# A change to a kernel

A Trainium2 kernel in raw Bass. Each change is traced through the code before it is run; then its result is given, and at the end why.

## The inputs

From the reference program:

~~~python
D_MODEL = 1024
BATCH = 1
SEQ = 256
DEPTH = 1
D_FF = 2816
PLE_DIM = 256
HG_HEADS = 4
HG_KDIM = 128
HG_VDIM = 128
HG_FDIM = HG_HEADS * HG_KDIM
HG_WIDTH = HG_HEADS * HG_VDIM
CHUNK = 64
MLA_HEADS = 4
Q_LORA = 256
KV_LORA = 128
NOPE_DIM = 128
ROPE_DIM = 64
V_DIM = 128
QK_DIM = NOPE_DIM + ROPE_DIM
MLA_WIDTH = MLA_HEADS * V_DIM
QBLOCK = 128
ROPE_THETA = 10000.0
MIX_WIDTH = HG_WIDTH + MLA_WIDTH
IN_SIZES = (HG_FDIM, HG_FDIM, HG_WIDTH, HG_WIDTH, Q_LORA, KV_LORA, ROPE_DIM)
IN_WIDTH = sum(IN_SIZES)
EPS = 1e-6
POOL_GROUPS = 4
POOL_WINDOWS = (2, 4, 8, 16)
POOL_GROUP_W = 128
POOL_W = POOL_GROUPS * POOL_GROUP_W
POOL_OUT_GROUP_W = D_MODEL // POOL_GROUPS
ATTN_HEADS = 16
HEAD_DIM = 64
ATTN_W = ATTN_HEADS * HEAD_DIM
Q_BLOCK = 128
N_BRANCH = 2
IN_W = POOL_W + 3 * ATTN_W + ATTN_HEADS + N_BRANCH * D_MODEL
PEER_HEADS = 8
N_KEYS = 128
N_EXPERTS = N_KEYS * N_KEYS
PEER_HALF = 128
PEER_KEY_DIM = 2 * PEER_HALF
PEER_TOPK = 16
TOK_CHUNK = 128
N_MOD = 6
def setup_inputs(seed=0):
    out = dict(first_inputs(seed))
    for name, value in second_inputs(seed + 1).items():
        if name != "x":
            out[name + "_2"] = value
    return out
def setup_inputs(seed=0):
    import zlib
    import numpy as np
    out = dict(_drawn_inputs(seed))
    spreads = {}
    factors = {'ln_ffn1': 4.16,
     'ln_mix': 2.889,
     'hg_out_norm': 4.942,
     'q_a_norm': 8.0,
     'kv_a_norm': 7.815,
     'ln_ffn2': 5.098,
     'ln_ple': 64.0,
     'norm1_g_2': 4.739,
     'pool_scale_2': 6.008,
     'norm2_g_2': 31.832,
     'final_g_2': 7.905}
    for name, (base, spread) in spreads.items():
        noise = np.random.default_rng([zlib.crc32(name.encode()), seed]).standard_normal(out[name].shape)
        drawn = base * np.exp(spread * noise) if base else spread * noise
        out[name] = __import__('jax').numpy.asarray(drawn.astype(out[name].dtype))
    for name, factor in factors.items():
        out[name] = (out[name] * factor).astype(out[name].dtype)
    return out
~~~

## The kernel

This version passes the check below. Parts that the changes do not touch are left out, as marked.

~~~python
from contextlib import ExitStack
import numpy as np
import concourse.bass as bass
from concourse import mybir
P = 128
T = 256
TB = T // P
D = 1024
C = D // P
FF = 2816
FC = FF // P
FB = FF // T
HH = 4
ROPE = 64
QK = 128 + ROPE
AH = 16
AD = 64
PH = 8
NK = 128
TK = 16
EPS = 1e-6
SLOT = C * T
TILE = SLOT // 2
RAW = 2
TILES = 4
BANKS = 4
# ... lines 27 to 30 left out
SLOTS = 16
GROUP = 4
GROUPS = TK // GROUP
FEW = 4
# ... lines 35 to 41 stand in the diff
I32 = mybir.dt.int32
U32 = mybir.dt.uint32
ALU = mybir.AluOpType
# ... lines 45 to 48 left out
S_IN = S_DOWN1 + C
N_IN = 10
S_OUT = S_IN + N_IN
S_FFN2 = S_OUT + 4
S_DOWN2 = S_FFN2 + 2 * FB
S_PLE = S_DOWN2 + C
S_IN2 = S_PLE + 4
N_IN2 = 22
S_OUT2 = S_IN2 + N_IN2
S_PQ = S_OUT2 + 4
S_END = S_PQ + PH
DOWN_SLOTS = C * FC // (2 * C)
def weight_slot(n):
    return n + (DOWN_SLOTS - C) * ((n >= S_IN) + (n >= S_PLE))
W_END = weight_slot(S_END)
def tiles_after(n):
    for first in (S_DOWN1, S_DOWN2):
        if first <= n < first + C:
            return 2 * weight_slot(first) + -(-FC * (n - first + 1) // C)
    return 2 * weight_slot(n) + 2
def on_vector(tile):
# ... lines 70 to 78 stand in the diff
    mine = on_vector(tile)
    return "low_dve" if mine else "low_pool", sum(on_vector(t) == mine for t in range(tile + 1))
# ... lines 81 to 86 stand in the diff
        out[name] = (at, at + width)
        at += width
    return out, at
VEC, N_VEC = columns([("ffn1", C), ("mix", C), ("ffn2", C), ("ple", C), ("final1", C), ("norm1", C),
                      ("norm2", C), ("pool_scale", C), ("hg_norm", HH), ("q_a", 2), ("kv_a", 1),
                      ("lb", 2 * HH), ("c", C), ("b_mod", 6 * C), ("b_f", 1)])
CON, N_CON = columns([("ident", P), ("swap", ROPE), ("causal", 2 * P), ("iota", TK), ("inv_freq", 1),
# ... lines 94 to 112 left out
def program(nc, a, out):
    with ExitStack() as ctx:
        sems = {}
        def S(name):
            if name not in sems:
                sems[name] = ctx.enter_context(nc.semaphore(name))
            return sems[name]
        def sb(name, shape, dt=F32):
            return ctx.enter_context(nc.sbuf_tensor(name, shape, dt))
        ps = ctx.enter_context(nc.psum_tensor("ps", [P, 8, 512], F32))
        ring = sb("ring", [P, RAW, SLOT])
# ... lines 124 to 126 left out
        keys = sb("keys", [P, 2 * PH, P])
        with nc.sbuf_tensor("rows_l", [P, 2 * D], F32) as rows_l:
# ... lines 129 to 132 left out
        sq = sb("sq", [P, C, T])
        ones = sb("ones", [P, P])
        zeros = sb("zeros", [P, P])
        pT = sb("pT", [P, 2, T])
        eps = sb("eps", [P, 2])
        mod = sb("mod", [P, 6 * C])
        coef = sb("coef", [P, 4 * C])
        silu = sb("silu", [P, 2, T])
        lb = sb("lb", [P, 8, HH])
        sin = sb("sin", [ROPE, T])
        with nc.sbuf_tensor("rows_s", [P, 2 * D], F32) as rows_s:
# ... lines 144 to 147 left out
        rstd = sb("rstd", [P, 2, T])
        rinv = sb("rinv", [P, 2 * TB])
        with nc.sbuf_tensor("rows_w", [P, 4, 2 * D], F32) as rows_w:
# ... lines 151 to 156 stand in the diff
            pass
        gh = sb("gh", [P, FC, T], F32R)
# ... lines 159 to 166 left out
        def heads(ap, n):
            return ap.rearrange("p (h t) -> p h t", h=n)
        def V(name, j=0, n=1):
            lo = VEC[name][0] + j
            return vec[:, lo:lo + n]
        def K(name, rows=P):
            lo, hi = CON[name]
            return con[0:rows, lo:hi]
        ident = K("ident")
# ... lines 176 to 215 left out
        qT = heads(e["qT"], 4)
        h2 = e["h2"].rearrange("p (b n) -> p b n", b=TB)
        gtrow, fgrow = small[:, PH * 512:PH * 512 + D], e["qT"]
        gtb = inv_count[:, :, :].rearrange("p g t -> p (g t)").rearrange("p (c t) -> p c t", c=C)
        rows_a = heads(e["rows"], 6)
        out_rows = h[:, :, :].rearrange("p c t -> p (c t)").rearrange("p (b n) -> p b n", b=TB)
        scores = small[:, 0:PH * 512].rearrange("p (h b n) -> p h b n", h=PH, b=TB)
        squares = scores[:, 0:4, 0, :]
        def pair(r):
            return ps[:, r, :].rearrange("p (t n) -> p t n", t=2)
        def prob_columns(pr, i):
            hd = i % 4
# ... lines 228 to 248 stand in the diff
        def unit(j):
            few = e["few"][:, j % FEW * 96:(j % FEW + 1) * 96]
            return {"expo": few[:, 0:16], "total": few[:, 16:17], "less": few[:, 17:18], "inv": few[:, 18:19],
                    "dots": few[:, 32:48], "act": few[:, 48:64], "w": few[:, 64:80], "index": few[:, 80:96].bitcast(U32),
# ... lines 253 to 260 left out
        def _(sp):
            def row(src, at):
                return src[at, :, :] if isinstance(at, int) else src[bass.ds(at, 1), :, :].rearrange("a p n -> p (a n)")
            def load(slot, turn=0):
                r, src = slot % RAW, row(a["w"], turn + slot)
                if slot >= RAW:
                    for t in range(2):
                        name, n = low_part(2 * (slot - RAW) + t)
                        sp.wait_ge(S(name), turn + n)
                        if not isinstance(turn, int):
                            sp.sem_inc(S("sp_waited"), 1)
                sp.dma_start(ring[:, r, :], src).then_inc(S(f"landed{r}"), 16)
            def load_mod(j, turn=0):
                r, src = j % MOD_RING, row(a["wmod"], turn + j)
                if j >= MOD_RING or not isinstance(turn, int):
                    sp.wait_ge(S("mod_summed"), turn + (j - MOD_RING + 1))
                sp.dma_start(wm[:, r, :, :].rearrange("p k n -> p (k n)"), src
                             ).then_inc(S(f"mod_landed{r}"), 16)
            def load_later(i):
# ... lines 280 to 288 left out
                if i == 5:
                    sp.dma_start(wf[:, :, :], a["wf"]).then_inc(S("small_landed"), 16)
                    sp.dma_start(pT[:, :, :], a["p"]).then_inc(S("p_landed"), 16)
                if i == 6:
                    sp.dma_start(keys[:, :, :], a["keys"]).then_inc(S("small_landed"), 16)
# ... lines 294 to 312 left out
            for half in range(2):
                at = slice(half * C // 2, (half + 1) * C // 2)
                sp.dma_start(h[:, at, :], a["x"][:, at, :]).then_inc(S(f"x_landed{half}"), 16)
            load(0)
            load(1)
            swiglu(0, 0)
            for slot in range(weight_slot(S_IN) + RAW, weight_slot(S_FFN2) + RAW):
# ... lines 320 to 327 stand in the diff
            sp.dma_start(out[P:T, 0:512], out_rows[:, 1, 0:512]).then_inc(S("stored"), 16)
            sp.wait_ge(S("stored"), 16 * 3)
        @block.tensor
        def _(pe):
            mm = nc.tensor.matmul
            def bank(n, turn=0):
                if n >= BANKS:
                    pe.wait_ge(S("banks_freed"), turn + (n - BANKS + 1))
                return n % BANKS
# ... lines 337 to 340 left out
            def features(n, turn=0, split_at=None, between=None, halves=(0, 1)):
                r = bank(n, turn)
                for t in halves:
                    tile = 2 * weight_slot(n) + t
                    hi, lo = split_tile(tile, turn)
                    to = pair(r)[:, t, :]
                    for k in range(C):
                        if split_at is not None and t == 0:
                            pe.wait_ge(S("high_x"), split_at * C + k + 1)
                        mm(to, hi[:, k, :], nh[:, k, :], start=(k == 0), stop=False)
                        mm(to, lo[:, k, :], nh[:, k, :], start=False, stop=False)
                    for k in range(C):
                        if split_at is not None and t == 0:
                            pe.wait_ge(S("low_x"), split_at * C + k + 1)
                        last = mm(to, hi[:, k, :], nl[:, k, :], start=False, stop=(k == C - 1))
                    last.then_inc(S("tiles_done"), 1)
                    if between and t == 0:
                        between()
            def tokens(n):
# ... lines 360 to 364 left out
                hi, lo = (w[:, at:at + 2, :].rearrange("p t (k n) -> p t k n", k=C) for w in (whi, wlo))
                for b in range(TB):
                    for k in range(C):
                        cols = slice(b * P, (b + 1) * P)
# ... lines 369 to 372 left out
                last.then_inc(S("tiles_done"), 2)
# ... lines 374 to 380 left out
            def keep_busy(n, bank):
                for _ in range(n):
                    mm(ps[:, bank, 3 * P:4 * P], ones[:, :], ones[:, :], start=True, stop=True, skip_group_check=True)
# ... lines 384 to 404 left out
            def swiglu(n, mod, blocks_before, m, split_at):
# ... lines 406 to 417 left out
                for j in range(C):
                    r = bank(first + j)
                    to = ps[:, r, 0:T]
                    for k in range(FC):
# ... lines 422 to 425 left out
                        if at % C == 0:
                            hi, lo = split_tile(tile)
# ... lines 428 to 431 left out
                        if w == C - 1:
                            last.then_inc(S("tiles_done"), 1)
# ... lines 434 to 449 left out
            def plain_spread():
                pe.wait_ge(S("plain_inverted"), 1)
                for b in range(TB):
# ... lines 453 to 459 stand in the diff
                        extra(j)
                    if j >= 1:
                        for c in (2 * j - 2, 2 * j - 1):
                            square_sum(m, c)
                            if plain:
# ... lines 465 to 471 stand in the diff
                    plain_sum(C - 1)
                else:
                    keep_busy(3, bank=(slot + 2) % BANKS)
# ... lines 475 to 482 left out
            def turn_probs(n, at):
                probs, inverse = at["pr"], at["dg"]
                pe.wait_ge(S("inverses"), 2 * n + 1)
                for hd in range(4):
                    cols = slice(hd * P, (hd + 1) * P)
# ... lines 488 to 495 left out
            def values(n, value):
# ... lines 497 to 501 left out
                last.then_inc(S("attended"), 1)
# ... lines 503 to 605 left out
            for hd in range(HH):
                to = ps[:, hd // 2, (hd % 2) * T:(hd % 2 + 1) * T]
                cols = slice(hd * P, (hd + 1) * P)
# ... lines 609 to 617 left out
            def mla_score(hd, b, to):
                at, upto = slice(b * P, (b + 1) * P), (b + 1) * P
                mm(to, qn[:, hd, at], kn[:, hd, 0:upto], start=True, stop=False)
                return mm(to, rot[0:ROPE, hd, at], rot[0:ROPE, HH, 0:upto], start=False, stop=True)
            def mla_value(hd):
                to = ps[:, 5 + hd // 2, (hd % 2) * T:(hd % 2 + 1) * T]
                pt = m["prT"]
                cols = slice(hd * P, (hd + 1) * P)
# ... lines 626 to 664 left out
            def fa_score(group):
                def score(hd, b, to):
                    head = 4 * group + hd
                    return mm(to, qp[:, head, b * P:(b + 1) * P], kp[:, head, 0:(b + 1) * P], start=True, stop=True)
                return score
            def fa_value(group):
                def value(hd):
                    head = 4 * group + hd
                    rows = slice((hd % 2) * AD, (hd % 2 + 1) * AD)
                    to = ps[rows, 4, (hd // 2) * T:(hd // 2 + 1) * T]
                    pt, cols = s["prT"], slice(head * AD, (head + 1) * AD)
# ... lines 676 to 702 left out
            pe.wait_ge(S("banks_freed"), S_IN2 + 8)
# ... lines 704 to 729 left out
            features(slot + 9, halves=(0,))
            pool_product(2)
            features(slot + 9, halves=(1,))
# ... lines 733 to 742 stand in the diff
                                  keys[:, 2 * hd + p, :], start=True, stop=True)
                last.then_inc(S("key_scores"), 1)
# ... lines 745 to 777 stand in the diff
                    for c in range(C):
# ... lines 779 to 802 stand in the diff
            own = Chain(act, S("act_own"), S("act_waited"))
            act.dma_start(vec[:, :], a["vec"]).then_inc(S("vec_landed"), 16)
# ... lines 805 to 807 left out
            def square(m, c):
                if m == 0:
                    act.wait_ge(S(f"x_landed{c // (C // 2)}"), 16)
                else:
                    n = {1: S_DOWN1, 2: S_OUT, 3: S_DOWN2, 4: S_PLE, 5: S_OUT2}[m] + (c if m in (1, 3) else c // 2)
                    product(n)
                    act.wait_ge(S("banks_freed"), n + 1)
# ... lines 815 to 817 left out
                fn(sq[:, c, :], h[:, c, :], ACT.Square, scale=scale).then_inc(S("squared"), 1)
            def plain_square(c):
                fn(ga[:, c, :], h[:, c, :], ACT.Square).then_inc(S("plain_squared"), 1)
            def load_root():
                fn(std[:, 1, 4:5], eps[:, 0:1], ACT.Sqrt)
            def root(m):
                act.wait_ge(S("sum_ready"), m + 1)
# ... lines 825 to 836 stand in the diff
                slot = tile // 2
                if tile % 2 == 0:
                    act.wait_ge(S(f"landed{slot % RAW}"), turn * (16 // RAW) + 16 * (slot // RAW + 1))
                if tile >= TILES:
                    act.wait_ge(S("tiles_done"), turn * 2 + (tile - TILES + 1))
                at = (tile % 2) * TILE
                fn(whi[:, tile % TILES, :], ring[:, slot % RAW, at:at + TILE], ACT.Copy).then_inc(S("high_w"), 1)
# ... lines 844 to 850 stand in the diff
                highs(tiles_after(n) + TILES, turn)
                act.wait_ge(S("tiles_done"), turn * 2 + tiles_after(n))
            def high_x(c, x=sq):
                fn(nh[:, c, :], x[:, c, :], ACT.Copy).then_inc(S("high_x"), 1)
# ... lines 855 to 867 left out
            def bounds_exp():
                act.wait_ge(S("lb_shifted"), 1)
                fn(lb[:, 2:4, :], lb[:, 0:2, :], ACT.Exp).then_inc(S("lb_exp"), 1)
# ... lines 871 to 874 left out
            def gate(n, b, before, turn=0):
# ... lines 876 to 878 left out
                fn(silu[:, :, :], pair(n % BANKS), ACT.Silu).then_inc(S("silu_ready"), 1)
                product(n + 1, turn)
                act.wait_ge(S("banks_freed"), turn + n + 2)
                fn(gh[:, 2 * b:2 * b + 2, :] if isinstance(b, int) else gh[:, bass.ds(b * 2, 2), :],
                   silu[:, :, :], ACT.Copy).then_inc(S("high_gu"), 1)
# ... lines 884 to 956 left out
            fn(ostd[:, :, :].rearrange("p h t -> p (h t)"), ps[:, 2:4, :].rearrange("p b n -> p (b n)"), ACT.Sqrt,
               bias=eps[:, 0:1], scale=1.0 / P).then_inc(S("hg_std"), 1)
# ... lines 959 to 1065 left out
            turned = 0
            def gate_exp(j):
                u = unit(j)
                act.wait_ge(S("chosen"), j + 1)
                fn(u["expo"], u["vals"][:, 32:48], ACT.Exp, bias=u["less"], accum_out=u["total"]
                   ).then_inc(S("gates_exp"), 1)
# ... lines 1072 to 1101 stand in the diff
                fn(u["act"][:, first:first + size], u["dots"][:, first:first + size], ACT.Gelu
                   ).then_inc(S("gelu_ready"), 1)
                act.wait_ge(S("weights"), j * GROUPS + q + 1)
                for k in range(first, first + size):
                    g = j * TK + k
                    if g >= DIAGS:
                        act.wait_ge(S("weighed"), g - DIAGS + 1)
                    fn(diagonal(g), ident, ACT.Copy, scale=u["w"][:, k:k + 1]).then_inc(S("diagonals"), 1)
            def finish(b):
                if b == 1:
                    fn(lb[:, 7, 3:4], eps[:, 0:1], ACT.Sqrt)
                for x in range(2):
                    at = slice(x * 512, (x + 1) * 512)
                    act.wait_ge(S("summed"), 2 * b + x + 1)
                    fn(squares[:, 2 * x:2 * x + 2, :], out_rows[:, b, at].rearrange("p (k n) -> p k n", k=2), ACT.Square,
                       accum_out=lb[:, 4 + b, x:x + 1]
                       ).then_inc(S("squares_summed"), 1)
                act.wait_ge(S("squares_summed"), 2 * b + 2)
# ... lines 1120 to 1128 stand in the diff
                    gate_exp(j + AHEAD)
                if j == PH + 1:
                    finish(0)
# ... lines 1132 to 1134 left out
            fn(out_rows[:, 1, 512:D], e["junk"][:, 512:D], ACT.Copy, scale=lb[:, 7, 1:2]).then_inc(S("second_ready"), 1)
            act.wait_ge(S("second_ready"), 1)
            act.dma_start(out[P:T, 512:D], out_rows[:, 1, 512:D]).then_inc(S("stored"), 16)
        @block.vector
        def _(dve):
            v = nc.vector
            own = Chain(dve, S("dve_own"), S("dve_waited"))
            def cols(ap, n):
# ... lines 1143 to 1145 left out
            def inverse_std(m):
                dve.wait_ge(S("std_ready"), m + 1)
                v.reciprocal(rinv[:, 0:TB], std[:, 0, 0:TB]).then_inc(S("root_inverted"), 1)
            def scaled(m, gain, to, sem):
# ... lines 1150 to 1153 left out
            def norm(m, gain, to, sem):
                inverse_std(m)
                scaled(m, gain, to, sem)
# ... lines 1157 to 1163 stand in the diff
            def product(n, turn=0):
                lows(tiles_after(n) + TILES, turn)
                dve.wait_ge(S("tiles_done"), turn * 2 + tiles_after(n))
            def low_x(at, x=sq):
                for c in range(C):
                    dve.wait_ge(S("high_x"), at * C + c + 1)
                    v.tensor_tensor(nl[:, c, :], x[:, c, :], nh[:, c, :].bitcast(F32), ALU.subtract
                                    ).then_inc(S("low_x"), 1)
            def low_shifted(at, first):
                for c in range(C):
                    dve.wait_ge(S("high_x"), at * C + c + 1)
                    v.scalar_tensor_tensor(nl[:, c, :], sq[:, c, :], mod[:, first + c:first + c + 1],
                                           nh[:, c, :].bitcast(F32), ALU.add, ALU.subtract).then_inc(S("low_x"), 1)
# ... lines 1177 to 1182 left out
            def angles(part):
                if part == 0:
                    rows = V("lb", 0, 2 * HH).rearrange("p (r h) -> p r h", r=2)
                    own(v.tensor_tensor(lb[:, 4, :], rows[:, 0, :], rows[:, 1, :], ALU.max))
                    v.tensor_tensor(lb[:, 0:2, :], rows, over(lb[:, 4, :], 2), ALU.subtract).then_inc(S("lb_shifted"), 1)
# ... lines 1188 to 1268 left out
            raw = heads(m["b1"], HH)
# ... lines 1270 to 1285 left out
            def widen(n):
                z = 2 ** n
                src, dst = m[f"b{n % 2}"], m[f"b{(n + 1) % 2}"]
                blocks = HH * T // z
# ... lines 1290 to 1420 left out
            def attended(group):
# ... lines 1422 to 1470 left out
            for j in range(4):
                product(S_OUT2 + j)
                for t in range(2):
                    c = 2 * j + t
                    ins = v.scalar_tensor_tensor(h[:, c, :], pair((S_OUT2 + j) % BANKS)[:, t, :],
# ... lines 1476 to 1482 stand in the diff
            work, index = e["wk"], e["sel"].bitcast(U32)
            cand = work[:, 0:256]
            def top16(values, to_values, to_index, spare):
                own(v.max(to_values[:, 0:8], values))
                v.max_index(to_index[:, 0:8], to_values[:, 0:8], values)
                own(v.match_replace(spare, to_values[:, 0:8], values, NEG))
                own(v.max(to_values[:, 8:16], spare))
# ... lines 1490 to 1496 stand in the diff
                u = unit(j)
                own(v.tensor_copy(work[:, 512:544], index))
                own(v.tensor_tensor(cand.rearrange("p (i j) -> p i j", i=TK), cols(u["vals"][:, 0:TK], TK),
                                    over(u["vals"][:, TK:2 * TK], TK), ALU.add))
                top16(cand, u["vals"][:, 32:48], index[:, 0:16], work[:, 256:512])
                v.tensor_scalar(u["less"], u["vals"][:, 32:33], -1.0, None, ALU.mult).then_inc(S("chosen"), 1)
            def choose_experts(j):
# ... lines 1504 to 1512 left out
                if j >= FEW:
                    dve.wait_ge(S("weighed"), (j - FEW + 1) * TK)
                v.scalar_tensor_tensor(unit(j)["index"], work[:, 576:592], float(NK), work[:, 592:608],
                                       ALU.mult, ALU.add).then_inc(S("indices"), 1)
            def choose(j, part):
# ... lines 1518 to 1521 left out
                elif part == 2:
                    choose_pairs(j)
                else:
                    choose_experts(j)
            def dots(j, first, size):
# ... lines 1527 to 1533 stand in the diff
            def weigh(j, q, first, size):
                u, at = unit(j), slice(first, first + size)
                if q == 0:
                    dve.wait_ge(S("gates_exp"), j + 1)
                    own(v.reciprocal(u["inv"], u["total"]))
                dve.wait_ge(S("gelu_ready"), j * GROUPS + q + 1)
                v.scalar_tensor_tensor(u["w"][:, at], u["act"][:, at], u["inv"], u["expo"][:, at], ALU.mult, ALU.mult
                                       ).then_inc(S("weights"), 1)
            def total(b):
                for x in range(2):
                    at = slice(x * 512, (x + 1) * 512)
                    if x == 0:
                        dve.wait_ge(S("half_weighed"), (b + 1) * PH)
                    else:
                        dve.wait_ge(S("weighed"), (b + 1) * PH * TK)
# ... lines 1549 to 1561 left out
            def scaled_last():
                for x in range(2):
                    at = slice(x * 512, (x + 1) * 512)
                    own(v.tensor_tensor(e["junk"][:, at], out_rows[:, 1, at], fgrow[:, at], ALU.mult))
                    dve.sem_inc(S("gained"), 1)
                inverse(1)
# ... lines 1568 to 1600 stand in the diff
                    dve.wait_ge(S("turned_copied"), 6)
                    dve.wait_ge(S("residual_turned"), 1)
                    dve.wait_ge(S("final_landed"), 16)
                    total(0)
                if j == PH + 2:
# ... lines 1606 to 1609 left out
        def _(pool):
# ... lines 1611 to 1615 left out
            g.memset(ones[:, :], 1.0).then_inc(S("constants"), 2)
            def split(n, upto):
                for tile in range(2 * weight_slot(n), 2 * weight_slot(upto)):
                    if not on_vector(tile):
                        low(g, pool, tile).then_inc(S("low_pool"), 1)
# ... lines 1621 to 1628 left out
            pool.wait_ge(S("tiles_done"), tiles_after(S_IN - 1))
# ... lines 1630 to 1633 left out
            pool.wait_ge(S("tiles_done"), tiles_after(S_PLE - 1))
# ... lines 1635 to 1645 left out
            pool.wait_ge(S("banks_freed"), S_IN2 + 14)
            t0 = 16
            n = S_IN2 + 16
            for dst, src, first, lag in ((s1, up, 0, 1), (s2, s1, 1, 2), (s4, s2, 1, 4), (s8, s4, 1, 8)):
# ... lines 1650 to 1652 left out
                if lag in (2, 8):
                    split(n, n + 1)
                    n += 1
            for k, src in enumerate((s1, s2, s4, s8)):
# ... lines 1657 to 1684 stand in the diff
TURN = (6.28125, 0.0019350051879882812, 3.01991598e-07)
TURN_INV = float(1.0 / (2.0 * np.pi))
HALF_TURN = 3.1415925
ROUND = float(1.5 * 2 ** 23)
def constants():
    con = np.zeros((P, N_CON), np.float32)
    def put(name, value, rows=P):
# ... lines 1692 to 1694 left out
    half = ROPE // 2
# ... lines 1696 to 1704 left out
    rows = np.arange(P) % 64
# ... lines 1706 to 1717 left out
def kernel(**inputs):
# ... lines 1719 to 1726 left out
    def blocks(w):
        k, n = w.shape[0] // P, w.shape[1] // P
        return w.reshape(k, P, n, P).transpose(2, 0, 1, 3).reshape(n * k, P, P)
# ... lines 1730 to 1779 left out
~~~

## The check

Each version is built for the chip and then run in the instruction-level simulator with its race detector on. The run must end, and the outputs must be finite and agree with the reference within bounds. A version can fail by a data race, a semaphore race, a deadlock, NaN or inf, wrong values, a read of memory that it has not written, or a refusal by the build. The simulator fills memory that was never written with NaN and refuses most reads of bytes that still belong to an earlier tile.

## Change 1, to the kernel above

~~~diff
--- before.py
+++ after.py
@@ -35,7 +35,6 @@
 DIAGS = 8
 UNITS = PH * TB
 ARENA = 18608
-Q_POOL = 3
 AHEAD = 2
 F32 = mybir.dt.float32
 F32R = mybir.dt.float32r
@@ -70,9 +69,7 @@
     n = tile // 2
     if weight_slot(S_IN2 + 2) <= n < weight_slot(S_OUT2 + 2):
         return True
-    if n >= weight_slot(S_PQ + Q_POOL):
-        return True
-    busy = any(weight_slot(lo) <= n < weight_slot(hi) for lo, hi in ((S_IN + 2, S_OUT + 2), (S_OUT2 + 2, S_END)))
+    busy = any(weight_slot(lo) <= n < weight_slot(hi) for lo, hi in ((S_IN + 2, S_OUT + 2), (S_OUT2 + 2, S_PQ)))
     busy = busy or n in (weight_slot(S_DOWN1) + 2, weight_slot(S_DOWN2) + 2)
     return tile % 2 == 0 and not busy
 def low_part(tile):
@@ -81,6 +78,26 @@
 def pick_groups(j):
     sizes = [GROUP] * GROUPS if j < UNITS - 1 else [GROUP, 2, 2, 2, 2, 1, 1, 1, 1]
     return [(q, sum(sizes[:q]), size) for q, size in enumerate(sizes)]
+def tensor_order():
+    def weighs(first, upto):
+        return [("weigh", g) for g in range(first, upto)]
+    def queries(first, upto):
+        return [("query", hd) for hd in range(first, upto)]
+    return (queries(0, 4) + weighs(0, 8) + queries(4, 5) + weighs(8, 12) + queries(5, 6) + weighs(12, 16)
+            + queries(6, 7) + weighs(16, 24) + queries(7, 8) + weighs(24, UNITS * TK))
+def query_home(hd):
+    return 6 + hd if hd < RAW else hd - RAW
+def row_homes():
+    homes = [(buffer, None) for buffer in range(PH, SLOTS)]
+    for step, n in tensor_order():
+        homes.append((query_home(n), ("queried", n + 2)) if step == "query" else (homes[n][0], ("weighed", n + 1)))
+    return homes[:UNITS * TK]
+HOMES = row_homes()
+LOOPED = 2
+assert all(HOMES[g][0] == HOMES[g - TK][0] for g in range((LOOPED + 1) * TK, UNITS * TK))
+def rows_landed(g):
+    buffer = HOMES[g][0]
+    return f"landed_rows{buffer}", 16 * sum(b == buffer for b, _ in HOMES[:g + 1])
 def columns(widths):
     at, out = 0, {}
     for name, width in widths:
@@ -151,6 +168,8 @@
             pass
         whi = sb("whi", [P, TILES, TILE], F32R)
         wlo = sb("wlo", [P, TILES, TILE], F32R)
+        with nc.sbuf_tensor("rows_x", [P, 2, 2 * D], F32) as rows_x:
+            pass
         nh = sb("nh", [P, C, T], F32R)
         nl = sb("nl", [P, C, T], F32R)
         with nc.sbuf_tensor("arena", [P, ARENA], F32) as arena:
@@ -228,21 +247,18 @@
             return pr[:, hd * P:(hd + 1) * P] if i < 4 else pr[:, 512 + hd * T:512 + (hd + 1) * T]
         def blocks(ap):
             return ap.rearrange("p (k n) -> p k n", k=C)
-        def expert_rows(g):
-            s = g % SLOTS
+        def buffer(s):
             if s < 6:
                 return rows_a[:, s, :]
-            if s == 6:
-                return sq[:, :, :].rearrange("p c t -> p (c t)")
-            if s < 9:
-                return (rows_s, rows_l)[s - 7][:, :]
-            last = W_END - 1
-            if s in (9, 12):
-                return ring[:, (last - (s == 9)) % RAW, :]
-            if s < 15:
-                n = (last - (s < 12)) % (TILES // 2)
-                return rows_w[:, n + (s in (11, 14)) * (TILES // 2), :]
-            return keys[:, :, :].rearrange("p n k -> p (n k)")
+            if s < 8:
+                return ring[:, (weight_slot(S_PQ) + s - 6) % RAW, :]
+            if s < 12:
+                return rows_w[:, s - 8, :]
+            if s < 14:
+                return rows_x[:, s - 12, :]
+            return (rows_s, rows_l)[s - 14][:, :]
+        def expert_rows(g):
+            return buffer(HOMES[g][0])
         def diagonal(g):
             home = (silu, pT)[g % DIAGS // 4][:, :, :].rearrange("p c t -> p (c t)")
             return home[:, g % 4 * P:(g % 4 + 1) * P]
@@ -320,8 +336,19 @@
                 load(slot)
             sp.wait_ge(S("tiles_done"), tiles_after(S_OUT))
             swiglu(weight_slot(S_FFN2), MODS // 2)
-            for slot in range(weight_slot(S_PLE) + RAW, W_END):
+            for slot in range(weight_slot(S_PLE) + RAW, weight_slot(S_PQ)):
                 load(slot)
+            def load_query(hd):
+                sp.dma_start(buffer(query_home(hd)), row(a["w"], weight_slot(S_PQ + hd))
+                             ).then_inc(S(f"query_landed{hd}"), 16)
+            sp.wait_ge(S("attended"), 5)
+            sp.wait_ge(S("low_x"), 7 * C)
+            for hd in range(RAW, 2 * RAW):
+                load_query(hd)
+            for hd in range(RAW):
+                load(weight_slot(S_PQ + hd))
+            for hd in range(2 * RAW, PH):
+                load_query(hd)
             sp.wait_ge(S("out_ready"), 1)
             sp.dma_start(out[0:P, :], out_rows[:, 0, :]).then_inc(S("stored"), 16)
             sp.wait_ge(S("out_ready"), 2)
@@ -453,7 +480,10 @@
                     last = mm(ps[:, 7, T + b * P:T + (b + 1) * P], rinv[:, TB + b:TB + b + 1].to_broadcast([P, P]), ident,
                               start=True, stop=True, skip_group_check=True)
                 last.then_inc(S("plain_spread"), 1)
-            def residual(slot, split_at, m, extra=None, plain=False):
+            def open_sums(bank):
+                mm(ps[:, bank, 0:T], zeros[:, :], ones[:, :].unsqueeze(1).to_broadcast([P, TB, P]), start=True,
+                   stop=False, skip_group_check=True)
+            def residual(slot, split_at, m, extra=None, plain=False, opened=()):
                 for j in range(4):
                     features(slot + j, split_at=None if j else split_at)
                     if extra:
@@ -465,7 +495,12 @@
                                 plain_sum(c)
                 square_sum(m, C - 2)
                 square_sum(m, C - 1)
-                keep_busy(3, bank=(slot + 2) % BANKS)
+                if opened:
+                    bank(slot + 4)
+                    for r in opened:
+                        open_sums(r)
+                else:
+                    keep_busy(3, bank=(slot + 2) % BANKS)
                 spread(m)
                 if plain:
                     plain_sum(C - 2)
@@ -733,10 +768,47 @@
             pool_product(3)
             pe.wait_ge(S("pool_read"), 3)
             fa_values(3)
-            residual(S_OUT2, 6, 5)
+            first_banks = (S_PQ % BANKS, 5)
+            residual(S_OUT2, 6, 5, opened=first_banks)
+            def query_weights(hd):
+                if hd < RAW:
+                    slot = weight_slot(S_PQ + hd)
+                    pe.wait_ge(S(f"landed{slot % RAW}"), 16 * (slot // RAW + 1))
+                else:
+                    pe.wait_ge(S(f"query_landed{hd}"), 16)
+                raw = buffer(query_home(hd))
+                return [blocks(raw[:, t * TILE:(t + 1) * TILE]) for t in range(2)]
+            def first_scores(b):
+                pe.wait_ge(S("queries_copied"), b + 1)
+                for p in range(2):
+                    last = mm(ps[:, 6 + b, p * P:(p + 1) * P], qT[:, p, b * P:(b + 1) * P], keys[:, p, :],
+                              start=True, stop=True)
+                last.then_inc(S("key_scores"), 1)
+            def first_query():
+                w = query_weights(0)
+                for b in range(TB):
+                    cols = slice(b * P, (b + 1) * P)
+                    for k in range(C):
+                        if b == 0:
+                            pe.wait_ge(S("shifted"), C + k + 1)
+                        for t in range(2):
+                            last = mm(ps[:, first_banks[b], t * P:(t + 1) * P], w[t][:, k, :], sq[:, k, cols],
+                                      start=False, stop=(k == C - 1), skip_group_check=True)
+                        if b == 1 and k == 1:
+                            first_scores(0)
+                    last.then_inc(S("queried"), 1)
+            def query(hd, between):
+                w = query_weights(hd)
+                r = bank(S_PQ + hd)
+                for t in range(2):
+                    for k in range(C):
+                        last = mm(pair(r)[:, t, :], w[t][:, k, :], sq[:, k, :], start=(k == 0), stop=(k == C - 1))
+                    if t == 0:
+                        between()
+                last.then_inc(S("queried"), 1)
             def key_scores(hd):
                 r = (S_PQ + hd) % BANKS
-                pe.wait_ge(S("queries_copied"), hd + 1)
+                pe.wait_ge(S("queries_copied"), hd + 2)
                 for b in range(TB):
                     for p in range(2):
                         last = mm(ps[:, r, (2 * b + p) * P:(2 * b + p + 1) * P], qT[:, hd % 2 * 2 + p, b * P:(b + 1) * P],
@@ -745,33 +817,18 @@
             turned = 0
             def turn_around(src, n):
                 nonlocal turned
-                if n == 0:
-                    pe.wait_ge(S("shifted"), 2 * C)
-                if turned >= 2:
+                if turned == 0:
+                    pe.wait_ge(S("first_copied"), 1)
+                elif turned == 1:
+                    pe.wait_ge(S("banks_freed"), S_PQ + 1)
+                else:
                     pe.wait_ge(S("turned_copied"), turned - 1)
                 b, half = n // 2, n % 2
                 for c in range(4):
-                    last = nc.tensor.transpose(ps[:, 5 + turned % 2, c * P:(c + 1) * P],
+                    last = nc.tensor.transpose(ps[:, 6 + turned % 2, c * P:(c + 1) * P],
                                                src[:, half * 4 + c, b * P:(b + 1) * P], ident)
                 last.then_inc(S("turned"), 1)
                 turned += 1
-            features(S_PQ, split_at=7)
-            key_scores(0)
-            for n in range(4):
-                turn_around(sq, n)
-            for hd in range(1, PH):
-                features(S_PQ + hd, between=(lambda: key_scores(hd - 1)) if hd >= 2 else None)
-                if hd == 3:
-                    pe.wait_ge(S("gate_columns"), 1)
-                    for n in range(2):
-                        if turned >= 2:
-                            pe.wait_ge(S("turned_copied"), turned - 1)
-                        for c in range(4):
-                            last = nc.tensor.transpose(ps[:, 5 + turned % 2, c * P:(c + 1) * P],
-                                                       gtb[:, n * 4 + c, :], ident)
-                        last.then_inc(S("turned"), 1)
-                        turned += 1
-            key_scores(PH - 1)
             def turn_residual():
                 pe.wait_ge(S("banks_freed"), S_END)
                 for b in range(TB):
@@ -779,24 +836,43 @@
                         last = nc.tensor.transpose(ps[:, 2 * b + c // 4, (c % 4) * P:(c % 4 + 1) * P],
                                                    h[:, c, b * P:(b + 1) * P], ident)
                 last.then_inc(S("residual_turned"), 1)
-            pe.wait_ge(S("turned_copied"), 6)
+            def weigh(acc, j, k, rows, first=False):
+                pe.wait_ge(S("diagonals"), j * TK + (k + 1))
+                half = mm(ps[:, acc, :], diagonal(k), rows[:, D:D + 512], start=first, stop=False,
+                          skip_group_check=True)
+                if k == TK - 1:
+                    half.then_inc(S("half_weighed"), 1)
+                mm(ps[:, acc + 1, :], diagonal(k), rows[:, D + 512:2 * D], start=first, stop=False,
+                   skip_group_check=True).then_inc(S("weighed"), 1)
             def weigh_unit(acc, j, opens=False):
                 for k in range(TK):
-                    rows, first = expert_rows(k), opens and k == 0
-                    pe.wait_ge(S("diagonals"), j * TK + (k + 1))
-                    half = mm(ps[:, acc, :], diagonal(k), rows[:, D:D + 512], start=first, stop=False,
-                              skip_group_check=True)
-                    if k == TK - 1:
-                        half.then_inc(S("half_weighed"), 1)
-                    mm(ps[:, acc + 1, :], diagonal(k), rows[:, D + 512:2 * D], start=first, stop=False,
-                       skip_group_check=True).then_inc(S("weighed"), 1)
+                    weigh(acc, j, k, expert_rows(LOOPED * TK + k), opens and k == 0)
             assert TK % SLOTS == 0 and TK % DIAGS == 0
-            for b in range(TB):
-                weigh_unit(4 + 2 * b, b * PH, opens=True)
-                if b == 0:
-                    turn_residual()
-                with pe.Fori(b * PH + 1, (b + 1) * PH) as j:
-                    weigh_unit(4 + 2 * b, j)
+            first_query()
+            for step, n in tensor_order():
+                if step == "weigh" and n < LOOPED * TK:
+                    weigh(4, n // TK, n % TK, expert_rows(n), n == 0)
+                    if n == 27:
+                        key_scores(PH - 1)
+                if step == "query" and n == 1:
+                    query(1, lambda: first_scores(1))
+                    for part in range(2):
+                        turn_around(sq, part)
+                    pe.wait_ge(S("gate_columns"), 1)
+                    for part in range(2):
+                        turn_around(gtb, part)
+                if step == "query" and n >= 2:
+                    query(n, lambda: key_scores(n - 1))
+                    if n == 2:
+                        for part in range(2, 4):
+                            turn_around(sq, part)
+            turn_residual()
+            pe.wait_ge(S("turned_copied"), 6)
+            with pe.Fori(LOOPED, PH) as j:
+                weigh_unit(4, j)
+            weigh_unit(6, PH, opens=True)
+            with pe.Fori(PH + 1, 2 * PH) as j:
+                weigh_unit(6, j)
         @block.scalar
         def _(act):
             fn = nc.scalar.activation
@@ -825,12 +901,14 @@
                 fn(std[:, 0, 0:TB], ps[:, 4, 0:T:P], ACT.Sqrt, bias=eps[:, 1:2] if m == 4 else eps[:, 0:1], scale=1.0 / D
                    ).then_inc(S("std_ready"), 1)
             def shift(k, first):
+                for c in range(C if k == 0 else 0):
+                    act.wait_ge(S("scaled"), c + 1)
+                    fn(nh[:, c, :], sq[:, c, :], ACT.Identity, bias=mod[:, first + c:first + c + 1]
+                       ).then_inc(S("high_x"), 1)
+                if k == 0:
+                    act.wait_ge(S("low_x"), 6 * C)
                 for c in range(C):
                     act.wait_ge(S("scaled"), k * C + c + 1)
-                    fn(nh[:, c, :], sq[:, c, :], ACT.Identity, bias=mod[:, first + c:first + c + 1]
-                       ).then_inc(S("high_x"), 1)
-                act.wait_ge(S("low_x"), (6 + 2 * k) * C)
-                for c in range(C):
                     fn(sq[:, c, :], sq[:, c, :], ACT.Identity, bias=mod[:, first + c:first + c + 1]
                        ).then_inc(S("shifted"), 1)
             def high(tile, turn=0):
@@ -844,7 +922,7 @@
             tile = 0
             def highs(n, turn=0):
                 nonlocal tile
-                while tile < min(n, 2 * W_END):
+                while tile < min(n, 2 * weight_slot(S_PQ)):
                     high(tile, turn)
                     tile += 1
             def product(n, turn=0):
@@ -1072,30 +1150,24 @@
             def turned_out(to):
                 nonlocal turned
                 act.wait_ge(S("turned"), turned + 1)
-                fn(to, ps[:, 5 + turned % 2, :], ACT.Copy).then_inc(S("turned_copied"), 1)
+                fn(to, ps[:, 6 + turned % 2, :], ACT.Copy).then_inc(S("turned_copied"), 1)
                 turned += 1
-            for hd in range(PH):
-                r = (S_PQ + hd) % BANKS
-                act.wait_ge(S("tiles_done"), tiles_after(S_PQ + hd))
-                if hd == 0:
-                    act.wait_ge(S("banks_freed"), S_PQ)
+            def first_out(b):
+                act.wait_ge(S("queried"), b + 1)
+                fn(qT[:, 0:2, b * P:(b + 1) * P], heads(ps[:, (S_PQ % BANKS, 5)[b], 0:T], 2), ACT.Copy
+                   ).then_inc(S("queries_copied"), 1)
+                act.wait_ge(S("key_scores"), b + 1)
+                fn(scores[:, 0, b, :], ps[:, 6 + b, 0:T], ACT.Copy).then_inc(S(("first_copied", "banks_freed")[b]), 1)
+            def query_out(hd):
+                act.wait_ge(S("queried"), hd + 2)
                 if hd >= 2:
-                    act.wait_ge(S("key_scores"), hd - 1)
-                fn(qT[:, hd % 2 * 2:hd % 2 * 2 + 2, :], pair(r), ACT.Copy).then_inc(S("queries_copied"), 1)
-                product(S_PQ + hd)
-                if hd == 3:
-                    for n in range(2):
-                        turned_out(gtrow[:, n * 512:(n + 1) * 512])
-                act.wait_ge(S("key_scores"), hd + 1)
-                fn(scores[:, hd, :, :].rearrange("p b n -> p (b n)"), ps[:, r, :], ACT.Copy
+                    act.wait_ge(S("key_scores"), hd)
+                fn(qT[:, hd % 2 * 2:hd % 2 * 2 + 2, :], pair((S_PQ + hd) % BANKS), ACT.Copy
+                   ).then_inc(S("queries_copied"), 1)
+            def scores_out(hd):
+                act.wait_ge(S("key_scores"), hd + 2)
+                fn(scores[:, hd, :, :].rearrange("p b n -> p (b n)"), ps[:, (S_PQ + hd) % BANKS, :], ACT.Copy
                    ).then_inc(S("banks_freed"), 1)
-                if hd == 0:
-                    for n in range(4):
-                        turned_out(h2[:, n // 2, (n % 2) * 512:(n % 2 + 1) * 512])
-                if hd == 5:
-                    for j in range(AHEAD):
-                        gate_exp(j)
-                    fn(lb[:, 7, 3:4], eps[:, 0:1], ACT.Gelu)
             def activate(j, q, first, size):
                 u = unit(j)
                 act.wait_ge(S("dotted"), j * TK + first + size)
@@ -1120,9 +1192,45 @@
                 act.wait_ge(S("first_half"), b + 1)
                 fn(lb[:, 6 + b, 0:1], lb[:, 4 + b, 1:2], ACT.Sqrt, bias=lb[:, 6 + b, 2:3], scale=1.0 / D
                    ).then_inc(S("last_std"), 1)
+            act.wait_ge(S("banks_freed"), S_PQ)
+            first_out(0)
+            first_out(1)
+            query_out(1)
+            for n in range(2):
+                turned_out(h2[:, 0, n * 512:(n + 1) * 512])
+            for n in range(2):
+                turned_out(gtrow[:, n * 512:(n + 1) * 512])
+            scores_out(1)
+            gate_exp(0)
+            query_out(2)
+            for n in range(2):
+                turned_out(h2[:, 1, n * 512:(n + 1) * 512])
+            scores_out(2)
+            gate_exp(1)
+            fn(lb[:, 7, 3:4], eps[:, 0:1], ACT.Gelu)
+            activate(0, 0, 0, GROUP)
+            query_out(3)
+            activate(0, 1, GROUP, GROUP)
+            scores_out(3)
+            activate(0, 2, 2 * GROUP, GROUP)
+            query_out(4)
+            scores_out(4)
+            activate(0, 3, 3 * GROUP, GROUP)
+            gate_exp(2)
+            query_out(5)
+            scores_out(5)
+            activate(1, 0, 0, GROUP)
+            activate(1, 1, GROUP, GROUP)
+            query_out(6)
+            activate(1, 2, 2 * GROUP, GROUP)
+            scores_out(6)
+            query_out(7)
+            scores_out(7)
             act.dma_start(fgrow, a["final_g"].partition_broadcast(P).rearrange("p a t -> p (a t)")
                           ).then_inc(S("final_landed"), 16)
-            for j in range(UNITS):
+            activate(1, 3, 3 * GROUP, GROUP)
+            gate_exp(3)
+            for j in range(LOOPED, UNITS):
                 for q, first, size in pick_groups(j):
                     activate(j, q, first, size)
                 if j + AHEAD < UNITS:
@@ -1157,7 +1265,7 @@
             tile = 0
             def lows(n, turn=0):
                 nonlocal tile
-                while tile < min(n, 2 * W_END):
+                while tile < min(n, 2 * weight_slot(S_PQ)):
                     if on_vector(tile):
                         low(v, dve, tile, turn).then_inc(S("low_dve"), 1)
                     tile += 1
@@ -1476,7 +1584,6 @@
                                                  mod[:, 2 * C + c:2 * C + c + 1], h[:, c, :], ALU.mult, ALU.add)
                 ins.then_inc(S("banks_freed"), 1)
             modulated_norm(5, V("norm2", 0, C), 4 * C)
-            low_shifted(7, 3 * C)
             v.tensor_tensor(gtb, cols(mod[:, 5 * C:6 * C], P),
                             ones[:, :].unsqueeze(1).to_broadcast([P, C, P]), ALU.mult).then_inc(S("gate_columns"), 1)
             iota = K("iota")
@@ -1490,7 +1597,10 @@
                 own(v.max_index(to_index[:, 8:16], to_values[:, 8:16], spare))
             def choose_keys(j, p):
                 head, b = j % PH, j // PH
-                dve.wait_ge(S("banks_freed"), S_PQ + head + 1)
+                if j == 0:
+                    dve.wait_ge(S("first_copied"), 1)
+                else:
+                    dve.wait_ge(S("banks_freed"), S_PQ + head + 1)
                 top16(scores[:, head, b, p * NK:(p + 1) * NK], unit(j)["vals"][:, p * 16:(p + 1) * 16],
                       index[:, p * 16:(p + 1) * 16], work[:, 256:256 + NK])
             def choose_pairs(j):
@@ -1527,7 +1637,8 @@
                 u = unit(j)
                 for k in range(first, first + size):
                     g = j * TK + k
-                    dve.wait_ge(S(f"landed_rows{g % SLOTS}"), 16 * (g // SLOTS + 1))
+                    landed, n = rows_landed(g)
+                    dve.wait_ge(S(landed), n)
                     own(v.tensor_tensor_reduce(out=e["junk"], in0=expert_rows(g)[:, 0:D], in1=h2[:, j // PH, :], scale=1.0,
                                                scalar=0.0, op0=ALU.mult, op1=ALU.add, accum_out=u["dots"][:, k:k + 1]))
                     dve.sem_inc(S("dotted"), 1)
@@ -1568,33 +1679,26 @@
                 dve.sem_inc(S("inverted"), 1)
                 v.tensor_scalar(out_rows[:, 1, 0:512], e["junk"][:, 0:512], lb[:, 7, 1:2], None, ALU.mult
                                 ).then_inc(S("out_ready"), 1)
-            def query_lows(n):
-                lows(2 * weight_slot(S_PQ + n) + 2)
             for part in range(GROUPS):
                 choose(0, part)
-            query_lows(3)
             choose(1, 0)
             choose(1, 1)
+            dve.wait_ge(S("turned_copied"), 2)
+            dots(0, 0, GROUP)
+            weigh(0, 0, 0, GROUP)
             choose(1, 2)
-            query_lows(4)
             choose(1, 3)
-            dve.wait_ge(S("turned_copied"), 4)
-            dots(0, 0, 2)
-            query_lows(5)
-            dots(0, 2, 2)
-            query_lows(6)
+            dots(0, GROUP, GROUP)
+            weigh(0, 1, GROUP, GROUP)
             choose(AHEAD, 0)
             choose(AHEAD, 1)
-            query_lows(7)
-            dots(0, GROUP, 2 * GROUP)
-            weigh(0, 0, 0, GROUP)
-            weigh(0, 1, GROUP, GROUP)
             for j in range(UNITS):
+                if j == PH:
+                    dve.wait_ge(S("turned_copied"), 6)
                 for q, first, size in pick_groups(j):
                     if j == 0 and q < 2:
                         continue
-                    if j > 0 or q > 2:
-                        dots(j, first, size)
+                    dots(j, first, size)
                     choose(j + AHEAD, q)
                     weigh(j, q, first, size)
                 if j == PH + 1:
@@ -1657,28 +1761,19 @@
                 own(g.tensor_tensor(pooled[:, k, :], src[:, 0, t0:t0 + T], inv_count[:, k, :], ALU.mult))
             split(n, n + 1)
             g.tensor_tensor(pooled[:, :, :], pooled[:, :, :], up[:, :, t0:t0 + T], ALU.subtract).then_inc(S("pooled"), 1)
-            split(n + 1, S_PQ + Q_POOL)
+            split(n + 1, S_PQ)
             def fetch(j, k):
                 g = j * TK + k
                 if k == 0:
                     pool.wait_ge(S("indices"), j + 1)
-                if g == 6:
+                home, freed = HOMES[g]
+                if freed:
+                    pool.wait_ge(S(freed[0]), freed[1])
+                if home == SLOTS - 1 and not freed:
                     pool.wait_ge(S("turned"), 4)
-                if g == 8:
-                    pool.wait_ge(S("turned"), 6)
-                if g in (9, 12):
-                    name, n = low_part(2 * (W_END - 2 + (g == 12)) + 1)
-                    pool.wait_ge(S(name), n)
-                if g in (10, 13):
-                    pool.wait_ge(S("tiles_done"), 2 * (W_END - (g == 10)))
-                if g == 15:
-                    pool.wait_ge(S("key_scores"), PH)
-                if g >= SLOTS:
-                    pool.wait_ge(S("weighed"), g - SLOTS + 1)
-                g_rows = expert_rows(g)
-                nc.gpsimd.indirect_dma_start(g_rows, None, a["expert_uv"],
+                nc.gpsimd.indirect_dma_start(buffer(home), None, a["expert_uv"],
                                              bass.IndirectOffsetOnAxis(ap=unit(j)["index"][:, k:k + 1], axis=0)
-                                             ).then_inc(S(f"landed_rows{g % SLOTS}"), 16)
+                                             ).then_inc(S(f"landed_rows{home}"), 16)
             for j in range(UNITS):
                 for k in range(TK):
                     fetch(j, k)
~~~

### Trace

1. Hunks in order.
- Constants: `Q_POOL` goes; `on_vector` treats only slots below `S_PQ` as busy.
- New `tensor_order`, `query_home`, `HOMES`, `LOOPED`, `rows_landed`.
- New SBUF `rows_x`, [P, 2, 2*D].
- `buffer(s)` renumbers the 16 row buffers; `sq` and `keys` leave the set.
- sp: ring loads end before `S_PQ`; `load_query` is new.
- pe: `open_sums`, `first_query`, `query`, `key_scores`, `weigh`, transposes in banks 6 and 7.
- act: `shift`, `highs` limit, `first_out`, `query_out`, `scores_out`, unrolled order.
- dve: `lows` limit, `low_shifted(7, ...)` removed, dots and choose order.
- pool: `fetch` uses `HOMES`.

2. `HOMES` by hand. Homes 0..7 of the list are buffers 8..15, so g=0..7 use 8..15, freed None. Steps then follow: query 0..3 give g=8..11 homes 6, 7, 0, 1, with `queried` 2, 3, 4, 5. Weighs 0..7 give g=12..19 homes 8..15. Query 4 gives g=20 home 2 (`queried` 6); weighs 8..11 give g=21..24 homes 6, 7, 0, 1; query 5 gives g=25 home 3; weighs 12..15 give g=26..29 homes 8..11; query 6 gives g=30 home 4; weighs 16..23 give g=31..38; query 7 gives g=39 home 5; weighs 24.. give g=40 on, so g=40+i takes the home of 24+i. From 40 on the period is 16, and the assert starts at 48 against 32: HOMES[48]=HOMES[32]. It holds.

3. Does the rolled loop use the right buffers? `expert_rows(LOOPED * TK + k)` is HOMES[32+k], the same as every later unit by the assert. `diagonal(k)` has period 8, so k stands for g. It closes.

4. `queried` counts: `first_query` increments twice (b=0, 1), then each query once; query n ends at n+2. `first_out(b)` waits b+1 and `query_out(hd)` hd+2. `queries_copied`: first_out gives 1, 2; query_out(hd) gives hd+2, which `key_scores(hd)` awaits. `key_scores`: first_scores gives 1, 2; hd gives hd+2. They agree.

5. Does act's `query_out(hd)` overwrite `qT` while pe reads it? hd=2 waits `key_scores` 2, the end of both first_scores; hd=3 waits 3, key_scores(1). hd=1 uses columns 2:4, free of heads here. It closes.

6. PE and act order. pe: first_query (first_scores(0) after b=1, k=1, awaiting `queries_copied` 1, from `queried` 1). Query 1 calls `bank(S_PQ+1)`, awaiting `banks_freed` S_PQ-2; its middle calls first_scores(1), which needs `queries_copied` 2. On act first_out(0) waits `key_scores` 1, then copies, then first_out(1) copies q. pe first_scores(1) issues, key_scores 2, act copies bank 7 and `banks_freed` reaches S_PQ+1. turn_around 0 waits `first_copied` 1 (bank 6), turn 1 waits `banks_freed` S_PQ+1 (bank 7). Good. turned=2 waits turned_copied 1, which act reaches after query_out(1), needing queried 3: query 1 has finished. `gate_columns` comes from dve. Then gtb parts; act's copies follow h2 in the same order. Query 2's middle is key_scores(1), needing queries_copied 3; then turns 4, 5 wait turned_copied 3, 4, which act makes before scores_out(1). No cycle.

7. Weighs 0..7 come between queries 3 and 4. They need diagonals 1..8, from activate(0,0) and activate(0,1). On act: after scores_out(2), gate_exp(1) waits `chosen` 2; activate(0,0) waits dotted 4 and weights 1; query_out(3) waits queried 5; activate(0,1) waits weights 2; scores_out(3) waits key_scores 5, which pe issues inside query(4), after weighs 0..7. Diagonals 8 are set before scores_out(3) on act, so pe proceeds. Then activate(0,2) needs dve dots(0, 8..11).

8. Dve order: choose(0,*), choose(1,0), choose(1,1), then turned_copied 2, dots(0,0..3), weigh(0,0), choose(1,2), choose(1,3), dots(0,4..7), weigh(0,1), choose(2,0), choose(2,1). choose(1,0) waits banks_freed S_PQ+2, scores_out(1). gate_exp(0) is after scores_out(1), and choose(0) does not need it. choose(2,0) waits S_PQ+3, scores_out(2), which precedes gate_exp(1) on act. gate_exp(1) needs choose(1,2), which needs weigh(0,0), which waits `gates_exp` 1 and `gelu_ready` 1. `gelu_ready` 1 comes from activate(0,0), which on act stands behind gate_exp(1), waiting `chosen` 2, issued by choose(1,2). On dve choose(1,2) stands behind weigh(0,0), which waits `gelu_ready` 1.

9. Is that a cycle? Quoted: act order `gate_exp(0)`, `query_out(2)`, `scores_out(2)`, `gate_exp(1)`, Gelu, `activate(0, 0, 0, GROUP)`. `gate_exp(j)` waits `S("chosen"), j + 1`. dve order: `dots(0, 0, GROUP)`, `weigh(0, 0, 0, GROUP)`, `choose(1, 2)`. `choose_pairs` ends with `.then_inc(S("chosen"), 1)`, and part 2 is `choose_pairs`. `weigh` waits `S("gelu_ready"), j * GROUPS + q + 1` = 1. `gelu_ready` is incremented in `activate` only, as far as printed. So act waits chosen 2, dve waits gelu_ready 1.

10. Could `chosen` reach 2 otherwise? choose(0, 2) gives 1; choose(1, 0) and choose(1, 1) are `choose_keys`, by the printed `elif part == 2` and the else. The omitted lines 1518 to 1521 cover parts 0 and 1, and `choose_keys(j, p)` takes p 0 and 1. Increments inside `top16` are `own` ones. Nothing printed lifts it. Both engines' programs are blocking waits in order; the Trainium skill states that VectorE and ScalarE queues are strict FIFO. In the earlier version dve ran choose(1, 2) and choose(1, 3) before weigh(0, 0), so the cycle was absent there.

11. Does something fail earlier? `shift` for k=1 now drops the high and low parts: each `sq` is shifted after `scaled`, and pe waits `shifted` C+k+1 at b=0; in-place, one element each. `first_banks` is (S_PQ % 4, 5): `open_sums` clears columns 0:T of both with zero products, after `bank(slot + 4)`. The later start=False writes add. Bank 5 at that time last held pooling or attention output, whose readers are in omitted lines. `spread(m)` uses bank 4 and writes no printed part of bank 5.

12. Query loads: `buffer(2..3)` are `rows_a` homes 0, 1 for hd=2, 3, after `attended` 5 and `low_x` 7*C. `low_x` totals: 7*C once low_x at index 6 ends, reached before the removed at=7. The ring slots 6, 7 follow: both splits of the previous ring tiles must be over, and `load` waits for them. `rows_x` adds 16 KiB per partition over earlier memory shared by the `with ... pass` form; it overlays `nh` and `nl`, 8 KiB each, whose last reads precede residual's end. g=4, 5 (buffers 12, 13) are fetched without a `freed` wait, but follow `indices` 1, which follows queries. No space growth.

13. The forecast: the waits of steps 8 and 9 close a cycle on every schedule: act at gate_exp(1) for `chosen` 2, dve at weigh(0, 0) for `gelu_ready` 1. Pe then stalls at diagonal 1, pool at its indices. The only unseen help would be another increment in omitted lines. Earlier places show no fault in the printed text. A hang is expected, with no wrong output before it.

Verdict before the run: it deadlocks (chance of passing: 4 in 100).

### Result

The version deadlocked.

~~~text
DeadlockException: Deadlock detected!
simulate(): machine quiescent with 61 timeline(s) still parked — deadlock:
  core 0 I-11928: parked on SemWait { wait: SyncWait { sync_type: semaphore, id: 173, ant_name: Some("weighed"), wait_mode: sem_ge_imm, wait_value: Some(1), wait_reg: None }, receive_overhead_ns: 8 }
  core 0 I-484: parked on SemWait { wait: SyncWait { sync_type: semaphore, id: 121, ant_name: Some("out_ready"), wait_mode: sem_ge_imm, wait_value: Some(1), wait_reg: None }, receive_overhead_ns: 0 }
  core 0 I-5972: parked on SemWait { wait: SyncWait { sync_type: semaphore, id: 172, ant_name: Some("diagonals"), wait_mode: sem_ge_imm, wait_value: Some(1), wait_reg: None }, receive_overhead_ns: 29 }
[cut]
~~~

## Trying a fix

Steps 8 and 9 found it. The message's `diagonals` 1 is pe's first weigh, `weighed` 1 pool's fetch of row 12, `out_ready` 1 sp's store; all wait behind that cycle, whose own waits are cut. `choose(1, 2)` must precede `weigh(0, 0, 0, GROUP)`, as in the loop's order.

~~~diff
--- before.py
+++ after.py
@@ -1686,6 +1686,6 @@
             dve.wait_ge(S("turned_copied"), 2)
             dots(0, 0, GROUP)
+            choose(1, 2)
             weigh(0, 0, 0, GROUP)
-            choose(1, 2)
             choose(1, 3)
             dots(0, GROUP, GROUP)
~~~

`chosen` reaches 2 before dve waits for `gelu_ready` 1, so act passes `gate_exp(1)` and reaches `activate(0, 0, 0, GROUP)`. Recounting the later waits through `scores_out(7)` and `gate_exp(3)` gives no second cycle. The swap changes no count and takes no space; units 0 and 1 use separate parts of `few`. What remains is a race or an overlap in left-out lines that the hang hid, a moderate risk. Chance of passing: 85 in 100.

The patched version passed the check.

The pass confirms the cycle of steps 8 and 9 and shows no second fault in the simulator; the patched version was not run on a chip. The swap cures it, keeps the whole change and gives up only `weigh(0, 0, ...)` going ahead of `choose(1, 2)` on `dve`. The try's "must precede" is too strong: by the code, `act` could instead issue `activate(0, 0, 0, GROUP)` before `gate_exp(1)`, which no run tested.

## Why change 1 failed

The deciding rule, that a wait blocks what follows it in an engine's stream, rests on the strict FIFO queues that step 10 cites, and the orders are the code's; the Trainium skill's page on hangs counts unsatisfiable semaphore waits as a cause. A chip would hang too; not run.

The trace in hindsight. The forecast was right, by the true cause: steps 8 and 9 decided it. Step 13 is false in "pool at its indices": `indices` 1 is met, and Pool parks later, at g=12. Step 12 is false in "`buffer(2..3)` are `rows_a` homes 0, 1 for hd=2, 3": `query_home` gives `buffer(0)` and `buffer(1)`. Its "over earlier memory" is loose: `nh` and `nl`, which `rows_x` overlays, are allocated after it and used before it. Its "which follows queries" is too broad: `indices` 1 needs only `first_copied` 1, which `first_scores(0)` allows in the middle of `first_query`. Step 1's "ring loads end before `S_PQ`" holds for the loop only, since `load(weight_slot(S_PQ + hd))` still brings queries 0 and 1 into the ring. Steps 10 and 11 leaned on left-out lines; the pass of the patched version settles, for the simulator, that the bank 5, `rows_x` and query-load doubts close.

To carry over. When a change interleaves the work of engines by hand, list each engine's waits in issue order and check that the increment behind each wait is not queued after a wait that only a later step of the waiting engine can meet, directly or through other engines. Here the increment to `chosen` 2 was queued after the wait for `gelu_ready` 1.
